# Start-up and layer hand-over reordered: second-half input preparation as an interleaved job, deferred convolution taps, and deferred second-half normalised input for the next layer

A Trainium2 kernel in Tile, reviewed for correctness before it was run.

## The reference

~~~python
import math
import jax, jax.numpy as jnp
from jax import lax
import numpy as np
D_MODEL = 1024
BATCH = 1
SEQ = 1024
DEPTH = 2
D_MIX = D_MODEL
DN_HEADS = 4
DN_HEAD_DIM = 128
DN_WIDTH = DN_HEADS * DN_HEAD_DIM
DN_CONV = 4
CHUNK = 64
SC_WIDTH = D_MIX - DN_WIDTH
SC_GROUPS = 4
SC_GROUP_DIM = SC_WIDTH // SC_GROUPS
SC_CONV = 3
D_FF = ((8 * D_MODEL + 3 * 256 - 1) // (3 * 256)) * 256
W_IN_COLS = 4 * DN_WIDTH + 2 * DN_HEADS + 3 * SC_WIDTH
EPS = 1e-6
kernel_name = 'hybrid_gdn_shortconv_swiglu'
def rms_norm(x, gain):
    xf = x.astype(jnp.float32)
    y = xf * lax.rsqrt(jnp.mean(xf * xf, axis=-1, keepdims=True) + EPS)
    return (y * gain.astype(jnp.float32)).astype(x.dtype)
def l2_normalize(x):
    return x * lax.rsqrt(jnp.sum(x * x, axis=-1, keepdims=True) + EPS)
def causal_depthwise_conv(x, w):
    K = w.shape[0]
    T = x.shape[1]
    xp = jnp.pad(x, ((0, 0), (K - 1, 0), (0, 0)))
    y = xp[:, 0:T, :] * w[0]
    for j in range(1, K):
        y = y + xp[:, j:j + T, :] * w[j]
    return y
def chunk_gated_delta_rule(q, k, v, g, beta):
    Bsz, T, H, DK = q.shape
    DV = v.shape[-1]
    C = CHUNK
    N = T // C
    q = q * (DK ** -0.5)
    def to_chunks(t):
        return t.reshape(Bsz, N, C, H, t.shape[-1]).transpose(0, 3, 1, 2, 4)
    q, k, v = to_chunks(q), to_chunks(k), to_chunks(v)
    g = jnp.cumsum(g.reshape(Bsz, N, C, H).transpose(0, 3, 1, 2), axis=-1)
    beta = beta.reshape(Bsz, N, C, H).transpose(0, 3, 1, 2)
    causal = jnp.tril(jnp.ones((C, C), dtype=bool))
    strict = jnp.tril(jnp.ones((C, C), dtype=bool), -1)
    decay = jnp.exp(jnp.where(causal, g[..., :, None] - g[..., None, :], -jnp.inf))
    k_beta = k * beta[..., None]
    v_beta = v * beta[..., None]
    lower = jnp.where(strict, jnp.einsum('bhncd,bhnmd->bhncm', k_beta, k) * decay, 0.0)
    a_mat = lower + jnp.eye(C, dtype=jnp.float32)
    rhs = jnp.concatenate([v_beta, k_beta * jnp.exp(g)[..., None]], axis=-1)
    sol = lax.linalg.triangular_solve(a_mat, rhs, left_side=True, lower=True, unit_diagonal=True)
    u, w = sol[..., :DV], sol[..., DV:]
    qk = jnp.einsum('bhncd,bhnmd->bhncm', q, k) * decay
    q_dec = q * jnp.exp(g)[..., None]
    k_dec = k * jnp.exp(g[..., -1:] - g)[..., None]
    g_last = jnp.exp(g[..., -1])
    def step(S, xs):
        qk_i, q_dec_i, k_dec_i, u_i, w_i, gl_i = xs
        v_new = u_i - jnp.einsum('bhck,bhkv->bhcv', w_i, S)
        o_i = jnp.einsum('bhck,bhkv->bhcv', q_dec_i, S) + jnp.einsum('bhcm,bhmv->bhcv', qk_i, v_new)
        S = S * gl_i[..., None, None] + jnp.einsum('bhck,bhcv->bhkv', k_dec_i, v_new)
        return S, o_i
    xs = (jnp.moveaxis(qk, 2, 0), jnp.moveaxis(q_dec, 2, 0), jnp.moveaxis(k_dec, 2, 0),
          jnp.moveaxis(u, 2, 0), jnp.moveaxis(w, 2, 0), jnp.moveaxis(g_last, 2, 0))
    S0 = jnp.zeros((Bsz, H, DK, DV), dtype=jnp.float32)
    _, o = lax.scan(step, S0, xs)
    return o.transpose(1, 0, 3, 2, 4).reshape(Bsz, T, H, DV)
def hybrid_layer(x, norm1_g, w_in, dn_conv_w, dn_a_log, dn_dt_bias, dn_norm_g,
                 sc_conv_w, sc_norm_g, w_out, norm2_g, ffn_w_gate, ffn_w_up, ffn_w_down):
    Bsz, T, _ = x.shape
    h = rms_norm(x, norm1_g)
    proj = h @ w_in
    o1 = 3 * DN_WIDTH
    o2 = o1 + DN_WIDTH
    o3 = o2 + DN_HEADS
    o4 = o3 + DN_HEADS
    qkv, z, b_in, a_in, sc_in = proj[..., :o1], proj[..., o1:o2], proj[..., o2:o3], proj[..., o3:o4], proj[..., o4:]
    qkv = jax.nn.silu(causal_depthwise_conv(qkv, dn_conv_w)).astype(jnp.float32)
    q = l2_normalize(qkv[..., :DN_WIDTH].reshape(Bsz, T, DN_HEADS, DN_HEAD_DIM))
    k = l2_normalize(qkv[..., DN_WIDTH:2 * DN_WIDTH].reshape(Bsz, T, DN_HEADS, DN_HEAD_DIM))
    v = qkv[..., 2 * DN_WIDTH:].reshape(Bsz, T, DN_HEADS, DN_HEAD_DIM)
    beta = jax.nn.sigmoid(b_in.astype(jnp.float32))
    g = -jnp.exp(dn_a_log.astype(jnp.float32)) * jax.nn.softplus(
        a_in.astype(jnp.float32) + dn_dt_bias.astype(jnp.float32))
    o_dn = chunk_gated_delta_rule(q, k, v, g, beta)
    zf = z.astype(jnp.float32).reshape(Bsz, T, DN_HEADS, DN_HEAD_DIM)
    o_dn = (o_dn * lax.rsqrt(jnp.mean(o_dn * o_dn, axis=-1, keepdims=True) + EPS)
            * dn_norm_g.astype(jnp.float32) * jax.nn.silu(zf))
    o_dn = o_dn.reshape(Bsz, T, DN_WIDTH).astype(x.dtype)
    gate_b, gate_c, hv = sc_in[..., :SC_WIDTH], sc_in[..., SC_WIDTH:2 * SC_WIDTH], sc_in[..., 2 * SC_WIDTH:]
    y = gate_b * causal_depthwise_conv(gate_c * hv, sc_conv_w)
    yf = y.astype(jnp.float32).reshape(Bsz, T, SC_GROUPS, SC_GROUP_DIM)
    yf = yf * lax.rsqrt(jnp.mean(yf * yf, axis=-1, keepdims=True) + EPS)
    o_sc = (yf * sc_norm_g.astype(jnp.float32).reshape(SC_GROUPS, SC_GROUP_DIM)).reshape(Bsz, T, SC_WIDTH).astype(x.dtype)
    x = x + jnp.concatenate([o_dn, o_sc], axis=-1) @ w_out
    h2 = rms_norm(x, norm2_g)
    x = x + (jax.nn.silu(h2 @ ffn_w_gate) * (h2 @ ffn_w_up)) @ ffn_w_down
    return x
def setup_inputs(seed: int = 0) -> dict:
    key = jax.random.key(seed)
    ks = jax.random.split(key, 16)
    f32 = jnp.float32
    def nrm(k, shape, scale):
        return jax.random.normal(k, shape, f32) * scale
    def gain(k, shape):
        return 1.0 + 0.02 * jax.random.normal(k, shape, f32)
    x = nrm(ks[0], (BATCH, SEQ, D_MODEL), 1.0)
    norm1_g = gain(ks[1], (DEPTH, D_MODEL))
    w_in = nrm(ks[2], (DEPTH, D_MODEL, W_IN_COLS), D_MODEL ** -0.5)
    dn_conv_w = nrm(ks[3], (DEPTH, DN_CONV, 3 * DN_WIDTH), DN_CONV ** -0.5)
    dn_a_log = jnp.log(jax.random.uniform(ks[4], (DEPTH, DN_HEADS), f32, 1.0, 16.0))
    dt = jnp.exp(jax.random.uniform(ks[5], (DEPTH, DN_HEADS), f32, math.log(1e-3), math.log(1e-1)))
    dn_dt_bias = dt + jnp.log(-jnp.expm1(-dt))
    dn_norm_g = gain(ks[6], (DEPTH, DN_HEAD_DIM))
    sc_conv_w = nrm(ks[7], (DEPTH, SC_CONV, SC_WIDTH), SC_CONV ** -0.5)
    sc_norm_g = gain(ks[8], (DEPTH, SC_WIDTH))
    w_out = nrm(ks[9], (DEPTH, D_MIX, D_MODEL), D_MIX ** -0.5)
    norm2_g = gain(ks[10], (DEPTH, D_MODEL))
    ffn_w_gate = nrm(ks[11], (DEPTH, D_MODEL, D_FF), D_MODEL ** -0.5)
    ffn_w_up = nrm(ks[12], (DEPTH, D_MODEL, D_FF), D_MODEL ** -0.5)
    ffn_w_down = nrm(ks[13], (DEPTH, D_FF, D_MODEL), D_FF ** -0.5)
    final_norm_g = gain(ks[14], (D_MODEL,))
    return {'x': x, 'norm1_g': norm1_g, 'w_in': w_in, 'dn_conv_w': dn_conv_w,
            'dn_a_log': dn_a_log, 'dn_dt_bias': dn_dt_bias, 'dn_norm_g': dn_norm_g,
            'sc_conv_w': sc_conv_w, 'sc_norm_g': sc_norm_g, 'w_out': w_out,
            'norm2_g': norm2_g, 'ffn_w_gate': ffn_w_gate, 'ffn_w_up': ffn_w_up,
            'ffn_w_down': ffn_w_down, 'final_norm_g': final_norm_g}
def reference(x, norm1_g, w_in, dn_conv_w, dn_a_log, dn_dt_bias, dn_norm_g, sc_conv_w,
              sc_norm_g, w_out, norm2_g, ffn_w_gate, ffn_w_up, ffn_w_down, final_norm_g):
    for l in range(DEPTH):
        x = hybrid_layer(x, norm1_g[l], w_in[l], dn_conv_w[l], dn_a_log[l], dn_dt_bias[l],
                         dn_norm_g[l], sc_conv_w[l], sc_norm_g[l], w_out[l], norm2_g[l],
                         ffn_w_gate[l], ffn_w_up[l], ffn_w_down[l])
    return rms_norm(x, final_norm_g)
_drawn_inputs = setup_inputs
def setup_inputs(seed=0):
    import zlib
    import numpy as np
    out = dict(_drawn_inputs(seed))
    spreads = {}
    factors = {'dn_norm_g': 5.197, 'sc_norm_g': 3.296, 'norm2_g': 3.07, 'final_norm_g': 2.871}
    for name, (base, spread) in spreads.items():
        noise = np.random.default_rng([zlib.crc32(name.encode()), seed]).standard_normal(out[name].shape)
        drawn = base * np.exp(spread * noise) if base else spread * noise
        out[name] = __import__('jax').numpy.asarray(drawn.astype(out[name].dtype))
    for name, factor in factors.items():
        out[name] = (out[name] * factor).astype(out[name].dtype)
    return out
~~~

## The kernel before

This version passed the check below.

Parts that the change does not touch are left out, as marked.

~~~python
from contextlib import ExitStack
import concourse.bass as bass
import concourse.tile as tile
from concourse import mybir
from concourse.masks import make_identity
from concourse._compat import with_exitstack
F32 = mybir.dt.float32
F32R = mybir.dt.float32r
I32 = mybir.dt.int32
AF = mybir.ActivationFunctionType
ALU = mybir.AluOpType
AX = mybir.AxisListType
PSUM = bass.MemoryType.PSUM
DRAM = bass.MemoryType.DRAM
P = 128
T = 1024
D = 1024
KD = D // P
HALF = 512
NH = 4
NC = T // P
DFF = 2816
NF = DFF // P
EPS = 1e-6
BASE = 32
LAG, TOK_LAG, SC_LAG, INV_LAG, GATE_LAG = 6, 36, 30, 110, 30
NHB = 32
QORD = ("P1", "P6", "P5", "P2", "P7", "P3", "P4")
ADDS = {"P1": (0,), "P6": (), "P5": (1, 3), "P2": (0,), "P7": (2, 3), "P3": (1,), "P4": (2,)}
BANKS = ("ch0", "ch1", "o0", "o1", "mm", "mm", "aux", "fx")
BT = {"P1": [("h", "h")] * 4, "P2": [("h", "h")] * 4, "P6": [("h", "h")] * 4, "P5": [("h", "h")] * 4,
# ... lines 32 to 34 left out
STG = ("pre", "h", "pre", "h", "pre", "h")
GJ = 3
NG = 3
# ... lines 38 to 41 left out
def tile_hybrid(ctx, tc, x, norm1_g, w_in, dn_conv_w, dn_a_log, dn_dt_bias, dn_norm_g,
# ... lines 43 to 45 left out
    V, S, G, PE = nc.vector, nc.scalar, nc.gpsimd, nc.tensor
    dma = nc.sync.dma_start
    DEPTH = norm1_g.shape[0]
    const = ctx.enter_context(tc.tile_pool(name="const", bufs=1))
    ring = ctx.enter_context(tc.tile_pool(name="ring", bufs=4))
    hpool = ctx.enter_context(tc.tile_pool(name="hpool", bufs=NHB))
    wp = ctx.enter_context(tc.tile_pool(name="wp", bufs=1))
    prep_ = ctx.enter_context(tc.tile_pool(name="prep", bufs=3))
    sm = ctx.enter_context(tc.tile_pool(name="sm", bufs=2))
    pp = ctx.enter_context(tc.tile_pool(name="pp", bufs=1, space=PSUM))
    SB = {"y": 2, "z": 4, "k": 4, "q": 4, "row": 2, "eta": 1, "sqp": 1, "kdec": 4, "v2": 4, "U": 4, "A": 4,
          "Y": 4, "ub": 1, "yb": 1, "rr0": 1, "rr1": 1}
    PB = {"tb": 1, "X": 1, "R": 2, "vn0": 1, "vn1": 1, "St": 6}
    phase = [None]
    PS = {"mm": 2, "fx": 1, "aux": 1, "ch0": 1, "ch1": 1, "o0": 1, "o1": 1}
    def sb(tag, name, shape=(P, HALF), dt=F32):
        if tag == "h":
            return hpool.tile([P, HALF], dt, tag=tag, name=name)
        if tag == "pre":
            t = prep_.tile([P, 16 + HALF], dt, tag=tag, name=name)
            return t[0:shape[0], 0:shape[-1]] if len(shape) == 2 else t[:, 0:HALF].rearrange("p (c i) -> p c i", i=shape[-1])
        if tag in PB:
            return phase[0].tile(list(shape), dt, tag=tag, bufs=PB[tag], name=name)
        return wp.tile(list(shape), dt, tag=tag, bufs=SB[tag], name=name)
    def pad_phase():
        G.memset(phase[0].tile([P, 16], F32, tag="pad16", bufs=1, name="pad16"), 0.0)
    def ps_(tag, name, shape=(P, HALF)):
        return pp.tile(list(shape), F32, tag=tag, bufs=PS[tag], name=name)
    dram = ctx.enter_context(tc.tile_pool(name="dram", bufs=1, space=DRAM))
    ident = const.tile([P, P], F32, name="ident")
    make_identity(nc, ident)
    ones1 = const.tile([P, 1], F32, name="ones1")
    G.memset(ones1, 1.0)
    tri = const.tile([P, P], F32, name="tri")
# ... lines 80 to 84 left out
    cst1 = const.tile([P, n_st1], F32, name="cst1")
    cst2 = const.tile([P, n_st2], F32, name="cst2")
    alog = const.tile([P, DEPTH, NH], F32, name="alog")
    dtb = const.tile([P, DEPTH, NH], F32, name="dtb")
    def c_norm1(l, k):
        return cst1[:, l * 8 + k:l * 8 + k + 1]
    def c_norm2(l, k):
        o = DEPTH * 8 + l * 8 + k
        return cst1[:, o:o + 1]
    def c_conv(l, j, c):
        o = DEPTH * 16 + l * 48 + j * 12 + c
        return cst1[:, o:o + 1]
# ... lines 97 to 102 left out
    xd = dram.tile([P, KD, T], F32, name="xd")
    od = [[dram.tile([P, HALF], F32, name=f"od{k}_{h}") for h in range(2)] for k in range(KD)]
    gd = dram.tile([32, P], F32, name="gd")
    USZ = 129 * 128
    ud = [dram.tile([4 * 129, 128], F32, name=f"ud{i}") for i in range(NH)]
    yd = [dram.tile([4 * 129, 128], F32, name=f"yd{i}") for i in range(NH)]
    wd = [dram.tile([4 * 129, 128], F32, name=f"wd{i}") for i in range(NH)]
    rd = dram.tile([32, P], F32, name="rd")
    hsd = [{q: dram.tile([P, HALF], F32, name=f"hs{p}_{q}") for q in (QORD if p < NG * GJ else QORD[:1] + QORD[3:4] + QORD[5:])}
           for p in range(NF // 2)]
    NB = P // BASE
# ... lines 114 to 117 left out
    def rsqrt(xin, shape, name, stream):
        y = sm.tile(shape, F32, tag=f"rs_y_{stream}", bufs=2, name=f"y_{name}")
        t = sm.tile(shape, F32, tag=f"rs_t_{stream}", bufs=1, name=f"t_{name}")
        h = sm.tile(shape, F32, tag=f"rs_h_{stream}", bufs=1, name=f"h_{name}")
# ... lines 122 to 133 left out
    def split_w(view, name, kd=KD, w=P, eng=None, tags=None):
        raw = ring.tile([P, kd, w], F32, tag="raw", bufs=3, name=f"raw_{name}")
        dma(raw, view)
        return split_raw(raw, name, eng, tags)
    turn = [None]
    def w_pair(shape, name):
        if turn[0] is not None:
            turn[0] = (turn[0] + 1) % 4
            if turn[0] == 3:
                ts = [phase[0].tile([P, D], F32R, tag=f"w{p}4", bufs=1, name=f"{p}_{name}") for p in ("hi", "lo")]
                return [t[:, :shape[1] * shape[2]].rearrange("p (k c) -> p k c", c=shape[2]) for t in ts]
        return [ring.tile(shape, F32R, tag=f"w{p}", bufs=3, name=f"{p}_{name}") for p in ("hi", "lo")]
    def split_raw(raw, name, eng=None, tags=None):
        if tags:
            hi, lo = [sb(t, f"{p}_{name}", list(raw.shape), F32R) for t, p in zip(tags, ("hi", "lo"))]
        else:
            hi, lo = w_pair(list(raw.shape), name)
        S.copy(hi, raw)
        (eng or V).tensor_tensor(lo, raw, hi.bitcast(F32), ALU.subtract)
        return hi, lo
    last_mm = [None]
    def mm3(ps, w, m, n, tick=None):
        for k in range(n):
            for i, j in ((0, 0), (0, 1), (1, 0)):
                last_mm[0] = PE.matmul(ps, lhsT=w(k)[i], rhs=m(k)[j], start=k + i + j == 0, stop=k + i == n).ins
                if tick:
                    tick()
    def hpair(name, k):
        return [hpool.tile([P, HALF], F32R, tag="h", name=f"h{p}_{name}_{k}") for p in ("hi", "lo")]
    def row_r(ssq, name, stream="n"):
        m = sm.tile([P, 4], F32, tag="rr", bufs=2, name=f"rr_{name}")
        V.tensor_scalar(m, ssq, 1.0 / D, EPS, ALU.mult, ALU.add)
        y = sm.tile([P, 4], F32, tag="rowr", bufs=4, name=f"rowr_{name}")
        V.tensor_copy(y, rsqrt(m, [P, 4], name, stream))
        return y
    def make_h(xs, r, gain, bc, name):
        for c in range(4):
            PE.matmul(bc[:, c * P:(c + 1) * P], lhsT=r[:, c:c + 1].broadcast_to([P, P]), rhs=ident,
                      start=True, stop=True)
        res = []
        for k in range(KD):
            hi, lo = hpair(name, k)
            t = sb("z", f"ht_{name}_{k}")
            V.scalar_tensor_tensor(t, xs(k), gain(k), bc, ALU.mult, ALU.mult)
            S.copy(hi, t)
            (G if k % 2 else V).tensor_tensor(lo, t, hi.bitcast(F32), ALU.subtract)
            res.append((hi, lo))
        return res
    def wsl(w):
        return lambda k: (w[0][:, k, :], w[1][:, k, :])
    XT0 = ["U", "row", "U", "eta", "U", "row", "U", "sqp"]
    XT1 = ["Y"] * 4 + ["A"] * 4
    pre_w = {}
    def w_in_tile(l, c0, name, w=P):
        key = (l, name)
        if key not in pre_w:
            pre_w[key] = split_w(w_in[l][:, c0:c0 + w].rearrange("(k p) c -> p k c", p=P), name, w=w)
        return pre_w.pop(key)
    def w_in_early(l):
        raw = sm.tile([P, KD, 8], F32, tag="ba_raw", bufs=1, name=f"raw_ba{l}")
        dma(raw, w_in[l][:, 2048:2056].rearrange("(k p) c -> p k c", p=P))
        raws = []
        for c0, name, eng in ((512, f"k{l}_0", V), (0, f"q{l}_0", G), (1024, f"v{l}_0", G)):
            t = ring.tile([P, KD, P], F32, tag="raw", bufs=3, name=f"raw_{name}")
            dma(t, w_in[l][:, c0:c0 + P].rearrange("(k p) c -> p k c", p=P))
            raws.append((t, name, eng))
        def split():
            both = sm.tile([P, KD, 16], F32R, tag="w_ba", bufs=1, name=f"w_ba{l}")
            S.copy(both[:, :, 0:8], raw)
            G.tensor_tensor(both[:, :, 8:16], raw, both[:, :, 0:8].bitcast(F32), ALU.subtract)
            pre_w[l, "ba"] = both
            for t, name, eng in raws:
                pre_w[l, name] = split_raw(t, name, eng)
        return split
    st1 = sb("rr0", "st1", (n_st1, P))
    st2 = sb("rr1", "st2", (n_st2, P))
    xts = []
    for c in range(4):
        xt = sb(("ub", "yb")[c], f"xt_{c}", (P, D)) if c < 2 else \
            ring.tile([P, D], F32, tag=("whi", "wlo")[c - 2], bufs=3, name=f"xt_{c}")
        dma(xt, x[0, c * P:(c + 1) * P, :])
        xts.append(xt)
    dma(st1[0:DEPTH * 8, :], norm1_g.rearrange("l (k p) -> (l k) p", p=P))
    dma(st1[DEPTH * 8:DEPTH * 16, :], norm2_g.rearrange("l (k p) -> (l k) p", p=P))
    dma(st1[DEPTH * 16:, :], dn_conv_w.rearrange("l j (c p) -> (l j c) p", p=P))
    dma(st2[0:DEPTH, :], dn_norm_g)
    dma(st2[DEPTH:DEPTH * 13, :], sc_conv_w.rearrange("l j (c p) -> (l j c) p", p=P))
    dma(st2[DEPTH * 13:DEPTH * 17, :], sc_norm_g.rearrange("l (c p) -> (l c) p", p=P))
    dma(st2[DEPTH * 17:, :], final_norm_g.rearrange("(k p) -> k p", p=P))
    split_early = w_in_early(0)
    dma(alog, bass.AP(dn_a_log.tensor, dn_a_log.offset, [[0, P], [NH, DEPTH], [1, NH]]))
    dma(dtb, bass.AP(dn_dt_bias.tensor, dn_dt_bias.offset, [[0, P], [NH, DEPTH], [1, NH]]))
    xp = [[None, None] for _ in range(4)]
    for c in range(4):
        for kk in range(2):
            xp[c][kk] = sb(("k", "q")[kk], f"xp_{c}_{kk}")
            dma(xp[c][kk], x[0, HALF + c * P:HALF + (c + 1) * P, kk * HALF:(kk + 1) * HALF])
    XTB = ("ch0", "ch1", "o0", "o1")
    xT = [[sb(XT0[k], f"xT0_{k}") for k in range(KD)], [sb(XT1[k], f"xT1_{k}") for k in range(KD)]]
    ss = sm.tile([P, 4], F32, tag="ss0", name="ss0")
    s2x = sm.tile([P, 4, 2], F32, tag="ss1", bufs=1, name="ss1_0")
    for c, xt in enumerate(xts):
        for kk in range(2):
            sq = sb("v2", f"sq0_{c}_{kk}")
            S.activation(sq, xt[:, kk * HALF:(kk + 1) * HALF], AF.Square, accum_out=s2x[:, c, kk:kk + 1])
        for kk in range(2):
            ps = ps_(XTB[(c * 2 + kk) % 4], f"xtp_{c}_{kk}", (P, 4, P))
            for k in range(4):
                PE.transpose(ps[:, k, :], xt[:, (kk * 4 + k) * P:(kk * 4 + k + 1) * P], ident)
            if c == 3 and kk == 0:
                V.tensor_tensor(ss, s2x[:, :, 0], s2x[:, :, 1], ALU.add)
                r = row_r(ss, "n1_0_0")
            for k in range(4):
                V.tensor_copy(xT[0][kk * 4 + k][:, c * P:(c + 1) * P], ps[:, k, :])
    for st, cst, n in ((st1, cst1, n_st1), (st2, cst2, n_st2)):
        ps = ps_("aux", "cps")
        PE.transpose(ps[:, :n], st, ident[:n, :n])
        V.tensor_copy(cst, ps[:, :n])
    split_early()
    h0 = make_h(lambda k: xT[0][k], r, lambda k: c_norm1(0, k), ps_("fx", "bc_n1_0_0"), "n1_0_0")
    for k in range(KD):
        dma(xd[:, k, 0:HALF], xT[0][k])
    def x_half1():
        s2x = sm.tile([P, 4, 2], F32, tag="ss1", bufs=1, name="ss1_1")
        for c in range(4):
            for kk in range(2):
                sq = sb("v2", f"sq1_{c}_{kk}")
                S.activation(sq, xp[c][kk], AF.Square, accum_out=s2x[:, c, kk:kk + 1])
                ps = ps_(XTB[(c * 2 + kk) % 4], f"xtp1_{c}_{kk}", (P, 4, P))
                for k in range(4):
                    PE.transpose(ps[:, k, :], xp[c][kk][:, k * P:(k + 1) * P], ident)
                for k in range(4):
                    (V.tensor_copy if kk else S.copy)(xT[1][kk * 4 + k][:, c * P:(c + 1) * P], ps[:, k, :])
        ss = sm.tile([P, 4], F32, tag="ss0", name="ss0_1")
        V.tensor_tensor(ss, s2x[:, :, 0], s2x[:, :, 1], ALU.add)
        r = row_r(ss, "n1_0_1")
        h = make_h(lambda k: xT[1][k], r, lambda k: c_norm1(0, k), ps_("fx", "bc_n1_0_1"), "n1_0_1")
        for k in range(KD):
            dma(xd[:, k, HALF:], xT[1][k])
        return h
    h1 = None
    S.activation(alog, alog, AF.Exp)
    zero = sb("kdec", "zero", (P, 4, P))
    G.memset(zero, 0.0)
    for t in yd + wd:
        dma(full_ap(t), zero)
    for l in range(DEPTH):
        with tc.tile_pool(name=f"mixer{l}", bufs=1, side="right") as phase[0]:
            w_l = w_in[l]
            hs = [h0, h1]
            sh4 = [P, 4, P]
            def aux(name, shape=(P, HALF)):
                return ps_("aux", name, shape)
            def fx(name, shape=(P, HALF)):
                return ps_("fx", name, shape)
            def bank(tag):
                return lambda name, shape: ps_(tag, name, shape)
            def wcols(c0, n=P):
                return w_l[:, c0:c0 + n].rearrange("(k p) c -> p k c", p=P)
            beta = sm.tile([P, NC, NH], F32, tag="beta", name=f"beta{l}", bufs=1)
            gcum = sm.tile([P, NC, NH], F32, tag="gcum", name=f"gcum{l}", bufs=1)
            neta = sm.tile([P, NC, NH], F32, tag="neta", name=f"neta{l}", bufs=1)
            ngl = sm.tile([P, NC, NH], F32, tag="ngl", name=f"ngl{l}", bufs=1)
            def ba():
                nm = f"{l}"
                wba = pre_w.pop((l, "ba"))
                tp2 = fx(f"ba_tp{nm}", (P, NC, 16))
                for half in range(2):
                    ps = ps_("mm", f"ba_ps{nm}_{half}", (16, HALF))
                    for k in range(KD):
                        for p in range(2):
                            PE.matmul(ps, lhsT=wba[:, k, :], rhs=hs[half][k][p], start=k + p == 0, stop=k + p == KD)
                    rows = sb("z", f"ba_rows{nm}_{half}", (16, HALF))
                    S.copy(rows, ps)
                    for c in range(4):
                        PE.transpose(tp2[:, half * 4 + c, :], rows[:, c * P:(c + 1) * P], ident[:16, :16])
                tph = sm.tile([P, NC, 8], F32, tag="ba_tph", bufs=1, name=f"ba_tph{nm}")
                tp = sm.tile([P, NC, 8], F32, tag="ba_tp", bufs=1, name=f"ba_tps{nm}")
# ... lines 312 to 314 left out
                def st(tag):
                    return sm.tile(sh, F32, tag=f"ba_{tag}", bufs=1, name=f"{tag}{nm}")
                e = st("e")
                V.tensor_scalar(e, tp[:, :, 0:NH], -87.0, None, ALU.max)
                S.activation(e, e, AF.Exp, scale=-1.0)
                V.tensor_scalar(e, e, 1.0, None, ALU.add)
                V.reciprocal(beta, e)
                y, w, s, s2, p_ = st("y"), st("w"), st("s"), st("e"), st("p")
                V.tensor_tensor(y, tp[:, :, NH:], dtb[:, l:l + 1, :].broadcast_to(sh), ALU.add)
                S.activation(w, y, AF.Abs)
                S.activation(w, w, AF.Exp, scale=-1.0)
                V.tensor_scalar(s, w, 2.0, None, ALU.add)
                V.reciprocal(s, s)
# ... lines 328 to 335 left out
                V.scalar_tensor_tensor(y, y, -1.0, alog[:, l:l + 1, :].broadcast_to(sh), ALU.mult, ALU.mult)
                gps = fx(f"gps{nm}")
                PE.matmul(gps[:, :32], lhsT=tri, rhs=y.rearrange("p c h -> p (c h)"), start=True, stop=True)
                V.tensor_copy(gcum, gps[:, :32].rearrange("p (c h) -> p c h", h=NH))
                gtp = fx(f"gtp{nm}", (32, HALF))
                PE.transpose(gtp[:, :P], gcum.rearrange("p c h -> p (c h)"), ident)
                grow = sm.tile([32, P], F32, tag="grow", bufs=1, name=f"grow{nm}")
                V.tensor_copy(grow, gtp[:, :P])
# ... lines 344 to 346 left out
                V.tensor_scalar(neta, neta, -1.0, None, ALU.mult)
            jobs = []
            def spawn(gen, lag=0):
                jobs.append([lag, gen])
            def move(job):
                with tc.issue_after(last_mm[0]):
                    try:
                        job[0] = next(job[1])
                    except StopIteration:
                        jobs.remove(job)
            def tick():
                for job in list(jobs):
                    job[0] -= 1
                    if job[0] <= 0:
                        move(job)
            def drain():
                while jobs:
                    move(min(jobs, key=lambda j: j[0]))
            def proj(w, half, name):
                ps = ps_("mm", f"ps_{name}")
                mm3(ps, wsl(w), lambda k: hs[half][k], KD, tick)
                return ps
            halos = {}
            def halo_of(key):
                if key not in halos:
                    halos[key] = sm.tile([P, 3], F32, tag=f"halo{key}", bufs=1, name=f"halo{key}_{l}")
                return halos[key]
            def conv_silu(ps, chan, key, half, dst, name):
                halo = halo_of(key)
                pre = sb("pre", f"pre_{name}", (P, 3 + HALF))
                if half == 0:
                    G.memset(pre[:, 0:3], 0.0)
                else:
                    V.tensor_copy(pre[:, 0:3], halo)
                S.copy(pre[:, 3:], ps)
                y = sb("y", f"y_{name}")
                S.activation(y, ps, AF.Copy, scale=c_conv(l, 3, chan))
                if half == 0:
                    V.tensor_copy(halo, pre[:, HALF:HALF + 3])
                for j in range(3):
                    V.scalar_tensor_tensor(y, pre[:, j:j + HALF], c_conv(l, j, chan), y, ALU.mult, ALU.add)
                th = pre[:, 0:HALF]
                S.activation(th, y, AF.Tanh, scale=0.5)
                V.scalar_tensor_tensor(dst, th, 1.0, y, ALU.add, ALU.mult)
            units = {}
            kvq_w = {}
            def kvq(hd, half, ty):
                c0, ch = {"k": (512, 4), "q": (0, 0), "v": (1024, 8)}[ty]
                if (hd, ty) not in kvq_w:
                    kvq_w[hd, ty] = w_in_tile(l, c0 + hd * P, f"{ty}{l}_{hd}")
                nm = f"{ty}{l}_{hd}_{half}"
                ps = proj(kvq_w[hd, ty], half, nm)
                dst = sb({"v": "z"}.get(ty, ty), f"{ty}T_{nm}")
                conv_silu(ps, ch + hd, f"c{ty}{hd}", half, dst, nm)
                units.setdefault((hd, half), {})[ty] = dst
            def sumsq(ps, dst, nm):
                sq = sb("sqp", f"sq{nm}", sh4)
                for c in range(4):
                    S.activation(sq[:, c, :], ps[:, c, :], AF.Square, accum_out=dst[:, c:c + 1])
            def transposed(src, nm, bank):
                t = bank(nm, sh4)
                for c in range(4):
                    PE.transpose(t[:, c, :], src[:, c * P:(c + 1) * P], ident)
                return t
            def s8(tag, nm, bufs=2, n=8):
                return sm.tile([P, n], F32, tag=f"d_{tag}", bufs=bufs, name=f"{tag}_{nm}")
            def key_tok(hd, half):
                nm = f"{l}_{hd}_{half}"
                u, ss = units[hd, half], stat(hd)["ss"]
                ktok = transposed(u["k"], f"ktok_{nm}", aux)
                u["kdec"] = sb("kdec", f"kdec_{nm}", sh4)
                S.copy(u["kdec"], ktok)
                sumsq(ktok, ss[:, half * 4:half * 4 + 4], f"k_{nm}")
            def query_tok(hd, half):
                nm = f"{l}_{hd}_{half}"
                qtok = transposed(units[hd, half]["q"], f"qtok_{nm}", fx)
                sumsq(qtok, stat(hd)["ss"][:, 8 + half * 4:12 + half * 4], f"q_{nm}")
            stats_of = {}
# ... lines 425 to 460 left out
            def gram(hd, half, slot):
# ... lines 462 to 466 left out
                U = sb("U", f"U_{nm}", sh4)
                A = sb("A", f"A_{nm}", sh4)
# ... lines 469 to 488 left out
            def invert(g):
                B = BASE
# ... lines 491 to 510 left out
            def merge(hd, half, slot):
                nm = f"{l}_{hd}_{half}"
                U = units[hd, half]["U"]
                Y = sb("Y", f"Y_{nm}", sh4)
                X = sb("X", f"X_{nm}", (P, 4, 64))
# ... lines 516 to 523 left out
                R = sb("R", f"R32_{nm}", (P, 4, 32))
# ... lines 525 to 541 left out
                R = sb("R", f"R64_{nm}", (P, 4, 64))
# ... lines 543 to 611 left out
            def zproj(hd, half, w):
# ... lines 613 to 616 left out
                z = sb("z", f"z_{nm}")
                V.scalar_tensor_tensor(z, th, 1.0, ps, ALU.add, ALU.mult)
                units[hd, half]["z"] = z
                gate(hd, half)
            def gate(hd, half):
                u = units[hd, half]
                if "on" not in u or "z" not in u or "gated" in u:
                    return
                u["gated"] = True
                z = u["z"]
                ot = transposed(u["on"].rearrange("p c i -> p (c i)"), f"ot_{l}_{hd}_{half}", aux)
                V.tensor_tensor(z, ot.rearrange("p c i -> p (c i)"), z, ALU.mult)
                dma(od[hd][half][:], z)
            sc_m = sm.tile([P, 4, NC], F32, tag="s_m", bufs=1, name=f"m_sc{l}")
            def sconv(g):
                w = [split_w(wcols(c0 + g * P), f"{t}sc{l}_{g}") for t, c0 in (("c", 2568), ("h", 3080), ("b", 2056))]
                for half in range(2):
                    nm = f"sc{l}_{g}_{half}"
                    pre = sb("pre", f"pre_{nm}", (P, 3 + HALF))
                    halo = halo_of(f"s{g}")
                    if half == 0:
                        G.memset(pre[:, 0:2], 0.0)
                    else:
                        V.tensor_copy(pre[:, 0:2], halo[:, 0:2])
                    m = pre[:, 2:2 + HALF]
                    S.copy(m, proj(w[0], half, f"c{nm}"))
                    V.tensor_tensor(m, proj(w[1], half, f"h{nm}"), m, ALU.mult)
                    if half == 0:
                        V.tensor_copy(halo[:, 0:2], pre[:, HALF:HALF + 2])
                    y = sb("y", f"y_{nm}")
                    S.activation(y, m, AF.Copy, scale=c_sconv(l, 2, g))
                    for j in range(2):
                        V.scalar_tensor_tensor(y, pre[:, j:j + HALF], c_sconv(l, j, g), y, ALU.mult, ALU.add)
                    V.tensor_tensor(y, proj(w[2], half, f"b{nm}"), y, ALU.mult)
                    dma(od[4 + g][half][:], y)
                    def stats_job(y=y, half=half, nm=nm):
                        sumsq(transposed(y, f"sp_{nm}", fx), sc_m[:, g, half * 4:half * 4 + 4], f"_{nm}")
                        yield from ()
                    spawn(stats_job(), SC_LAG)
            def sc_norm():
                nm = f"sc{l}"
                m = sc_m.rearrange("p g c -> p (g c)")
                V.tensor_scalar(m, m, 1.0 / P, EPS, ALU.mult, ALU.add)
                r = rsqrt(m, [P, 32], f"r_{nm}", "s")
                yield 16
                rp = fx(f"rt_{nm}", (32, HALF))
                PE.transpose(rp[:, :P], r, ident)
                rrow = sm.tile([32, P], F32, tag="grow", bufs=1, name=f"rrow_{nm}")
                V.tensor_copy(rrow, rp[:, :P])
                dma(rd[:], rrow)
            def call(fn, *args):
                fn(*args)
                yield from ()
            def head(hd, group):
                order = [(ty, half) for half in range(2) for ty in "kqv"] if hd == 0 else \
                    [(ty, half) for ty in "kqv" for half in range(2)]
                for ty, half in order:
                    if hd == 0 and (ty, half) == ("k", 1):
                        if l == 0:
                            hs[1] = x_half1()
                        ba()
                        decay(0, 0)
                    if ty == "v" and hd + half > 0:
                        decay(hd, half)
                    kvq(hd, half, ty)
                    if ty == "k":
                        spawn(call(key_tok, hd, half), TOK_LAG)
                    elif ty == "q":
                        spawn(call(query_tok, hd, half), TOK_LAG)
                def finish():
                    head_stats(hd)
                    yield 16
                    for half in range(2):
                        gram(hd, half, (hd % 2) * 2 + half)
                        yield 12
                    for half in range(2):
                        value_tok(hd, half)
                        yield 8
                    if group is not None:
                        spawn(group, 0)
                spawn(finish(), TOK_LAG)
            def group(g):
                yield 12
                invert(g)
                yield INV_LAG
                for half in range(2):
                    for hd in (2 * g, 2 * g + 1):
                        yield from merge(hd, half, (hd % 2) * 2 + half)
                    yield LAG
                    yield from chain(g, half)
            head(0, None)
            head(1, group(0))
# ... lines 709 to 715 left out
            for g in range(1, 4):
                sconv(g)
            spawn(sc_norm(), SC_LAG + 4)
            w = [split_w(wcols(1536 + hd * P), f"z{l}_{hd}") for hd in (2, 3)]
            for half in range(2):
# ... lines 721 to 724 left out
        with tc.tile_pool(name=f"ffn{l}", bufs=1, side="right") as phase[0]:
            last_layer = l + 1 == DEPTH
            turn[0] = 3
            def accum_sq(acc, src, d, name):
                if d == 0:
                    S.activation(acc[0], src, AF.Square)
                    return
                sq = sb("z", f"sq_{name}")
                S.activation(sq, src, AF.Square)
                if d + 1 < KD:
                    V.tensor_tensor(acc[0], acc[0], sq, ALU.add)
                else:
                    acc.append(sq)
            def psx(name, shape=(P, HALF)):
                return ps_("fx", name, shape)
            def stats(acc, name):
# ... lines 741 to 745 left out
            def split(src, tags, name, eng=V):
                res = []
                for tag, p in zip(tags, ("hi", "lo")):
                    nm = f"{p}_{name}"
                    res.append(hpool.tile([P, HALF], F32R, tag="h", name=nm) if tag == "h"
# ... lines 751 to 754 left out
            B = {q: [] for q in QORD}
            cnt = [0, 0, 0]
            class Weights:
# ... lines 758 to 766 left out
                def load(self, i):
                    self.m.append(ring.tile([P, 2 * self.nj, P], F32, tag="raw", bufs=3, name=f"m{i}_{self.name}"))
# ... lines 769 to 809 left out
            SGT = ("U", "U", "eta", "sqp")
            HDT = ("Y", "Y", "A", "A")
# ... lines 812 to 964 left out
            NP = NF // 2
# ... lines 966 to 984 left out
            def load_x(dp):
                for d in (2 * dp, 2 * dp + 1):
                    for half in range(2):
                        xT[half][d] = sb((XT0, XT1)[half][d], f"xT{l}_{half}_{d}")
                        dma(xT[half][d], xd[:, d, half * HALF:(half + 1) * HALF])
            def xs(k, half, xT=xT):
                return xT[half][k]
            def dn_view(g, dp):
                rows = slice(g * GJ * 2 * P, (g + 1) * GJ * 2 * P)
                return lambda i: ffn_w_down[l][rows, (2 * dp + i) * P:(2 * dp + i + 1) * P].rearrange(
                    "(k p) c -> p k c", p=P)
            u2 = [None] * 4
            tail = list(range(NG * GJ * 2, NF))
            hid = {}
            def tail_half(half):
                for m in tail:
                    t = staged(hsd[m // 2][("P1", "P2", "P4", "P3")[half * 2 + m % 2]], f"ft{l}_{half}_{m}")
                    hid[half, m] = split(t, (("k", "q"), ("kdec", "v2"))[m % 2] if half else ("h", "h"), f"f{l}_{half}_{m}")
            def dn_w(n):
                return Weights(dn_view(n // 4, n % 4), GJ, f"d{l}_{n // 4}_{n % 4}").rest()
# ... lines 1005 to 1007 left out
            for g in range(NG):
                for dp in range(4):
                    n = g * 4 + dp
                    nm = f"d{l}_{g}_{dp}"
                    if n + 2 < NG * 4:
                        ws.append(dn_w(n + 2))
                    if n < 3:
                        load_x(n + 1)
                    if n == NG * 4 - 1:
                        tail_half(0)
                    for q in QORD:
                        ps = prod(q, ws[n], Bd, GJ, nm)
                        if q == "P1" and g == 0:
                            u2[dp] = sb("z", f"u2_{nm}")
                            S.copy(u2[dp], ps)
                        elif q in ("P1", "P6"):
                            V.tensor_tensor(u2[dp], u2[dp], ps, ALU.add)
                        for o in ADDS[q]:
                            t = xs(2 * dp + o // 2, o % 2)
                            V.tensor_tensor(t, ps, t, ALU.add)
                        if dp == 3 and g + 1 < NG:
                            bprep(g + 1, q, nxt)
                    if g + 1 == NG:
                        for o in (1, 2, 3):
                            t = xs(2 * dp + o // 2, o % 2)
                            G.tensor_tensor(t, t, u2[dp], ALU.add)
                if g + 1 < NG:
                    Bd, nxt = nxt, {}
            def end(half, acc):
                nonlocal h0, h1
                r = stats(acc[half], f"n1_{l + 1}_{half}")
                if not last_layer:
                    for k in range(KD):
                        dma(xd[:, k, half * HALF:(half + 1) * HALF], xs(k, half))
                    if half == 0:
                        turn[0] = None
                        w_in_early(l + 1)()
                    h = make_h(lambda k: xs(k, half), r, lambda k: c_norm1(l + 1, k),
                               psx(f"bc1_{l + 1}_{half}"), f"n1_{l + 1}_{half}")
                    if half == 0:
                        h0 = h
                    else:
                        h1 = h
                    return
                for c in range(4):
                    ts_ = slice(half * HALF + c * P, half * HALF + (c + 1) * P)
                    tl = slice(c * P, (c + 1) * P)
                    xt = ring.tile([P, D], F32, tag="raw", bufs=3, name=f"xo_{half}_{c}")
                    for kk in range(2):
                        ps = ps_(("ch0", "ch1", "o0", "o1")[(c * 2 + kk) % 4], f"fp_{half}_{c}_{kk}", (P, 4, P))
                        for k in range(4):
                            PE.transpose(ps[:, k, :], xg[half][kk * 4 + k][:, tl], ident)
                        xo, pf = xt[:, kk * HALF:(kk + 1) * HALF], ps.rearrange("p k i -> p (k i)")
                        if kk:
                            S.activation(xo, pf, AF.Copy, scale=r[:, c:c + 1])
                        else:
                            V.tensor_scalar(xo, pf, r[:, c:c + 1], None, ALU.mult)
                    dma(out[0, ts_, :], xt)
            tail_half(1)
            wdn = [split_w(ffn_w_down[l][m * P:(m + 1) * P, :].rearrange("p (k c) -> p k c", c=P), f"d{l}_{m}",
                           tags=None if m > tail[0] else ("ub", "yb")) for m in tail]
            acc = [[sb("pre", f"acc1_{l}_{h}")] for h in range(2)]
            xg = [[], []]
            for half in range(2):
                for d in range(KD):
                    ps = ps_(("mm", "mm", "aux", "ch0", "ch1", "o0", "o1")[cnt[2] % 7], f"pd{l}_{d}_{half}")
                    cnt[2] += 1
                    mm3(ps, lambda i: (wdn[i][0][:, d, :], wdn[i][1][:, d, :]), lambda i: hid[half, tail[i]], len(tail))
                    V.tensor_tensor(xs(d, half), ps, xs(d, half), ALU.add)
                    accum_sq(acc[half], xs(d, half), d, f"1_{l}_{half}_{d}")
                    if last_layer:
                        t = hpool.tile([P, HALF], F32, tag="h", name=f"xg_{half}_{d}")
                        S.activation(t, xs(d, half), AF.Copy, scale=cst2[:, DEPTH * 17 + d:DEPTH * 17 + d + 1])
                        xg[half].append(t)
                end(half, acc)
            pad_phase()
_INS = ['x', 'norm1_g', 'w_in', 'dn_conv_w', 'dn_a_log', 'dn_dt_bias', 'dn_norm_g', 'sc_conv_w',
        'sc_norm_g', 'w_out', 'norm2_g', 'ffn_w_gate', 'ffn_w_up', 'ffn_w_down', 'final_norm_g']
_OUTS = [((1, 1024, 1024), 'float32')]
def kernel(**inputs):
# ... lines 1088 to 1094 left out
    for name in _INS:
        a = _np.ascontiguousarray(inputs[name])
        arrays[f"in_{name}_dram"] = a
        args.append(nc.dram_tensor(f"in_{name}_dram", a.shape, _mybir.dt.from_np(a.dtype), kind="ExternalInput").ap())
    for i, (shape, dtype) in enumerate(_OUTS):
        dt = _mybir.dt.from_np(_np.dtype(dtype))
        args.append(nc.dram_tensor(f"out_{i}_dram", shape, dt, kind="ExternalOutput").ap())
    with _tile.TileContext(nc) as tc:
        tile_hybrid(tc, *args)
    r = _run(nc, [arrays], core_ids=[0])
# ... lines 1105 to 1107 left out
~~~

## The change

The change shortens the idle stretches at the start of each mixer. In layer 0 the transposes, statistics and normalisation of the second half of x become a generator that runs between the first projections' matmuls, and the k and q convolution taps wait until that generator is done. At the hand-over to layer 1, the normalised tiles of half 1 are built only after the first k projection has been issued, so that TensorE can begin on half 0. Early weight loads and splits are moved ahead of small constants that are needed later.

~~~diff
--- before.py
+++ after.py
@@ -189,22 +189,22 @@
         if key not in pre_w:
             pre_w[key] = split_w(w_in[l][:, c0:c0 + w].rearrange("(k p) c -> p k c", p=P), name, w=w)
         return pre_w.pop(key)
     def w_in_early(l):
-        raw = sm.tile([P, KD, 8], F32, tag="ba_raw", bufs=1, name=f"raw_ba{l}")
-        dma(raw, w_in[l][:, 2048:2056].rearrange("(k p) c -> p k c", p=P))
         raws = []
         for c0, name, eng in ((512, f"k{l}_0", V), (0, f"q{l}_0", G), (1024, f"v{l}_0", G)):
             t = ring.tile([P, KD, P], F32, tag="raw", bufs=3, name=f"raw_{name}")
             dma(t, w_in[l][:, c0:c0 + P].rearrange("(k p) c -> p k c", p=P))
             raws.append((t, name, eng))
+        raw = sm.tile([P, KD, 8], F32, tag="ba_raw", bufs=1, name=f"raw_ba{l}")
+        dma(raw, w_in[l][:, 2048:2056].rearrange("(k p) c -> p k c", p=P))
         def split():
+            for t, name, eng in raws:
+                pre_w[l, name] = split_raw(t, name, eng)
             both = sm.tile([P, KD, 16], F32R, tag="w_ba", bufs=1, name=f"w_ba{l}")
             S.copy(both[:, :, 0:8], raw)
             G.tensor_tensor(both[:, :, 8:16], raw, both[:, :, 0:8].bitcast(F32), ALU.subtract)
             pre_w[l, "ba"] = both
-            for t, name, eng in raws:
-                pre_w[l, name] = split_raw(t, name, eng)
         return split
     st1 = sb("rr0", "st1", (n_st1, P))
     st2 = sb("rr1", "st2", (n_st2, P))
     xts = []
@@ -215,13 +215,13 @@
         xts.append(xt)
     dma(st1[0:DEPTH * 8, :], norm1_g.rearrange("l (k p) -> (l k) p", p=P))
     dma(st1[DEPTH * 8:DEPTH * 16, :], norm2_g.rearrange("l (k p) -> (l k) p", p=P))
     dma(st1[DEPTH * 16:, :], dn_conv_w.rearrange("l j (c p) -> (l j c) p", p=P))
+    split_early = w_in_early(0)
     dma(st2[0:DEPTH, :], dn_norm_g)
     dma(st2[DEPTH:DEPTH * 13, :], sc_conv_w.rearrange("l j (c p) -> (l j c) p", p=P))
     dma(st2[DEPTH * 13:DEPTH * 17, :], sc_norm_g.rearrange("l (c p) -> (l c) p", p=P))
     dma(st2[DEPTH * 17:, :], final_norm_g.rearrange("(k p) -> k p", p=P))
-    split_early = w_in_early(0)
     dma(alog, bass.AP(dn_a_log.tensor, dn_a_log.offset, [[0, P], [NH, DEPTH], [1, NH]]))
     dma(dtb, bass.AP(dn_dt_bias.tensor, dn_dt_bias.offset, [[0, P], [NH, DEPTH], [1, NH]]))
     xp = [[None, None] for _ in range(4)]
     for c in range(4):
@@ -244,34 +244,38 @@
                 V.tensor_tensor(ss, s2x[:, :, 0], s2x[:, :, 1], ALU.add)
                 r = row_r(ss, "n1_0_0")
             for k in range(4):
                 V.tensor_copy(xT[0][kk * 4 + k][:, c * P:(c + 1) * P], ps[:, k, :])
-    for st, cst, n in ((st1, cst1, n_st1), (st2, cst2, n_st2)):
+    def columns(st, cst, n):
         ps = ps_("aux", "cps")
         PE.transpose(ps[:, :n], st, ident[:n, :n])
         V.tensor_copy(cst, ps[:, :n])
+    columns(st1, cst1, n_st1)
     split_early()
     h0 = make_h(lambda k: xT[0][k], r, lambda k: c_norm1(0, k), ps_("fx", "bc_n1_0_0"), "n1_0_0")
     for k in range(KD):
         dma(xd[:, k, 0:HALF], xT[0][k])
     def x_half1():
+        nonlocal h1
+        columns(st2, cst2, n_st2)
+        yield 6
         s2x = sm.tile([P, 4, 2], F32, tag="ss1", bufs=1, name="ss1_1")
-        for c in range(4):
-            for kk in range(2):
-                sq = sb("v2", f"sq1_{c}_{kk}")
-                S.activation(sq, xp[c][kk], AF.Square, accum_out=s2x[:, c, kk:kk + 1])
-                ps = ps_(XTB[(c * 2 + kk) % 4], f"xtp1_{c}_{kk}", (P, 4, P))
-                for k in range(4):
-                    PE.transpose(ps[:, k, :], xp[c][kk][:, k * P:(k + 1) * P], ident)
-                for k in range(4):
-                    (V.tensor_copy if kk else S.copy)(xT[1][kk * 4 + k][:, c * P:(c + 1) * P], ps[:, k, :])
+        for k in range(KD):
+            kk, c_ = k // 4, k % 4
+            sq = sb("v2", f"sq1_{k}")
+            S.activation(sq, xp[c_][kk], AF.Square, accum_out=s2x[:, c_, kk:kk + 1])
+            ps = ps_(XTB[k % 4], f"xtp1_{k}", (P, 4, P))
+            for c in range(4):
+                PE.transpose(ps[:, c, :], xp[c][kk][:, c_ * P:(c_ + 1) * P], ident)
+            S.copy(xT[1][k], ps.rearrange("p c i -> p (c i)"))
+            yield 4
         ss = sm.tile([P, 4], F32, tag="ss0", name="ss0_1")
         V.tensor_tensor(ss, s2x[:, :, 0], s2x[:, :, 1], ALU.add)
         r = row_r(ss, "n1_0_1")
-        h = make_h(lambda k: xT[1][k], r, lambda k: c_norm1(0, k), ps_("fx", "bc_n1_0_1"), "n1_0_1")
+        yield 10
+        h1 = make_h(lambda k: xT[1][k], r, lambda k: c_norm1(0, k), ps_("fx", "bc_n1_0_1"), "n1_0_1")
         for k in range(KD):
             dma(xd[:, k, HALF:], xT[1][k])
-        return h
     h1 = None
     S.activation(alog, alog, AF.Exp)
     zero = sb("kdec", "zero", (P, 4, P))
     G.memset(zero, 0.0)
@@ -382,13 +386,15 @@
                 y = sb("y", f"y_{name}")
                 S.activation(y, ps, AF.Copy, scale=c_conv(l, 3, chan))
                 if half == 0:
                     V.tensor_copy(halo, pre[:, HALF:HALF + 3])
-                for j in range(3):
-                    V.scalar_tensor_tensor(y, pre[:, j:j + HALF], c_conv(l, j, chan), y, ALU.mult, ALU.add)
-                th = pre[:, 0:HALF]
-                S.activation(th, y, AF.Tanh, scale=0.5)
-                V.scalar_tensor_tensor(dst, th, 1.0, y, ALU.add, ALU.mult)
+                def taps():
+                    for j in range(3):
+                        V.scalar_tensor_tensor(y, pre[:, j:j + HALF], c_conv(l, j, chan), y, ALU.mult, ALU.add)
+                    th = pre[:, 0:HALF]
+                    S.activation(th, y, AF.Tanh, scale=0.5)
+                    V.scalar_tensor_tensor(dst, th, 1.0, y, ALU.add, ALU.mult)
+                return taps
             units = {}
             kvq_w = {}
             def kvq(hd, half, ty):
                 c0, ch = {"k": (512, 4), "q": (0, 0), "v": (1024, 8)}[ty]
@@ -396,10 +402,10 @@
                     kvq_w[hd, ty] = w_in_tile(l, c0 + hd * P, f"{ty}{l}_{hd}")
                 nm = f"{ty}{l}_{hd}_{half}"
                 ps = proj(kvq_w[hd, ty], half, nm)
                 dst = sb({"v": "z"}.get(ty, ty), f"{ty}T_{nm}")
-                conv_silu(ps, ch + hd, f"c{ty}{hd}", half, dst, nm)
                 units.setdefault((hd, half), {})[ty] = dst
+                return conv_silu(ps, ch + hd, f"c{ty}{hd}", half, dst, nm)
             def sumsq(ps, dst, nm):
                 sq = sb("sqp", f"sq{nm}", sh4)
                 for c in range(4):
                     S.activation(sq[:, c, :], ps[:, c, :], AF.Square, accum_out=dst[:, c:c + 1])
@@ -669,17 +675,37 @@
                 yield from ()
             def head(hd, group):
                 order = [(ty, half) for half in range(2) for ty in "kqv"] if hd == 0 else \
                     [(ty, half) for ty in "kqv" for half in range(2)]
+                late = []
+                if (l, hd) == (0, 0):
+                    spawn(x_half1(), 8)
                 for ty, half in order:
+                    first = hd + half == 0
                     if hd == 0 and (ty, half) == ("k", 1):
                         if l == 0:
-                            hs[1] = x_half1()
+                            while jobs and jobs[0][1].gi_code.co_name == "x_half1":
+                                move(jobs[0])
+                            hs[1] = h1
                         ba()
                         decay(0, 0)
                     if ty == "v" and hd + half > 0:
                         decay(hd, half)
-                    kvq(hd, half, ty)
+                    taps = kvq(hd, half, ty)
+                    if (l, first, ty) == (0, True, "v"):
+                        while jobs and jobs[0][1].gi_code.co_name == "x_half1":
+                            move(jobs[0])
+                    if l == 0 and first and ty != "v":
+                        late.append((taps, key_tok if ty == "k" else query_tok))
+                        continue
+                    for t, job in late:
+                        t()
+                        spawn(call(job, hd, half), LAG)
+                    late = []
+                    taps()
+                    if l and first and ty == "k":
+                        with tc.issue_after(last_mm[0]):
+                            hs[1] = h1()
                     if ty == "k":
                         spawn(call(key_tok, hd, half), TOK_LAG)
                     elif ty == "q":
                         spawn(call(query_tok, hd, half), TOK_LAG)
@@ -1041,12 +1067,13 @@
                         dma(xd[:, k, half * HALF:(half + 1) * HALF], xs(k, half))
                     if half == 0:
                         turn[0] = None
                         w_in_early(l + 1)()
-                    h = make_h(lambda k: xs(k, half), r, lambda k: c_norm1(l + 1, k),
-                               psx(f"bc1_{l + 1}_{half}"), f"n1_{l + 1}_{half}")
+                    def h():
+                        return make_h(lambda k: xs(k, half), r, lambda k: c_norm1(l + 1, k),
+                                      ps_("fx", f"bc1_{l + 1}_{half}"), f"n1_{l + 1}_{half}")
                     if half == 0:
-                        h0 = h
+                        h0 = h()
                     else:
                         h1 = h
                     return
                 for c in range(4):
~~~

## The check

The check is the build for the chip, then a run in the instruction-level simulator with its race detector on. The run must end, and the outputs must be finite and agree with the reference within bounds. The ways it can end:

A. it passes
B. a data race: two accesses to the same memory (SBUF, PSUM or DRAM) that nothing orders, a PSUM bank conflict among them
C. a semaphore race: a wait that different increments can meet, or an increment or clear that is not ordered with a wait and can change what the wait sees
D. deadlock or hang: instructions wait on each other for ever, whether the build finds the cycle, the simulator stops, or the run times out
E. NaN or inf turns up in an output or on the way
F. wrong values: finite, but they differ from the reference by more than the check allows
G. a read of memory that was never written or still holds another tile's data, or an access out of bounds
H. the build refuses the kernel: no space, an operand or instruction that the hardware rules do not allow, or a check of the builder such as low-precision accumulation
I. the chip stops the program with an error

## The review, before the run

**Job schedule, layer 0.** `spawn(x_half1(), 8)` runs against 24 ticks per `proj`.
- In the k projection, tick 8 runs `columns(st2, ...)`, and ticks 14, 18 and 22 run blocks 0 to 2.
- In the q projection, ticks 2, 6, 10, 14 and 18 run blocks 3 to 7, and tick 22 runs `row_r`.
- In the v projection, tick 8 runs `make_h` and sets `h1`.

So `hs[1] = h1` at ("k", 1) finds a list. The `while ... co_name == "x_half1"` loops have nothing left to move. `last_mm[0]` is set before every `move`.

**New transposes.** With `kk, c_ = k // 4, k % 4`, `ps[:, c, :]` holds feature block k for token block c, which is the layout of `xT[1][k]`. The eight squares cover every (`c_`, `kk`) of `s2x`. Safe.

**Slots of k and q.** All four slots of each tag hold `xp`. `kT` and `qT` are first written in `taps`, traced after the transposes that free `xp`. Those transposes follow only k and q matmuls through `issue_after`. No cycle.

**Slots of y (2) and pre (3).** `y_k` and `y_q` stay live while `y_v` wants a third slot. `y_v` waits for `taps` of k, which needs a k slot, which needs blocks 0 to 3. None of these depends on v, so ready work can pass it. The three `pre` tiles just fit.

**PSUM.** `mm` has two slots. `ps_k` is freed by `S.copy(pre[:, 3:], ps)` and the Copy activation, neither deferred, so `ps_v` gets a bank. `fx`, `aux` and the `XTB` banks turn over through tracked reads. Tile orders the accesses, so no race or bank conflict is visible.

**h pool.** 16 + 16 tiles fit `NHB = 32` in both layers.

**cst2.** It is written at tick 8, before the traced uses of `c_sconv` and the other gains in later work. Safe.

**Weight order.** `w_in_early` still loads and splits the same tiles under the same keys. Safe.

**Deferred h1 for layer 1: least trusted.** `end` now stores a function: `h1 = h`. Its body is `make_h(lambda k: xs(k, half), r, lambda k: c_norm1(l + 1, k), ...)`. The head calls it under `if l and first and ty == "k"`, which is in layer 1.

What it captures:
- `half` and `r` are locals of that `end` call, so they keep their values.
- `xs` is still layer 0's function, because the next definition comes in layer 1's FFN. Its `xT=xT` default fixes the tiles. The tiles are in `wp` under tags Y and A, and the shown mixer code writes those tags only later.
- `l` is the loop variable of `tile_hybrid`, and Python looks it up at the call. The closure was made with l = 0, but it runs with l = 1.

`c_norm1(l + 1, k)` therefore becomes `c_norm1(2, k)`, which returns `cst1[:, 16 + k:17 + k]`. With DEPTH = 2, `norm1_g` fills columns 0 to 15. `c_norm2(0, k)` starts at `DEPTH * 8` = 16. Half 1 of layer 1 is thus scaled by `norm2_g[0]` instead of `norm1_g[1]`.

The columns are written and in bounds, so neither the simulator nor the builder objects. The tile names become `n1_2_1`, which is harmless. Half 0 is right because `h0 = h()` runs at once with l = 0.

Size of the error: `setup_inputs` multiplies `norm2_g` by 3.07 and leaves `norm1_g` near 1. All projections of tokens 512 to 1023 in layer 1 come out about three times too large. The l2 norm hides part of this for q and k, apart from the silu. The sigmoid for beta, the softplus decay, v, z and the short convolution do not cancel it. The change is of order one in the second half of the output, and it stays finite.

Chances: A 3%, B 1%, C 1%, D 4%, E 1%, F 87%, G 2%, H 1%, I 0%.

Forecast: F.

## The result

The version gave wrong values.

~~~text
output 0 (1, 1024, 1024): relative error 4.623e-01 (under 2e-2 is asked for); farthest at (0, 981, 650): 6.223110198974609 for -3.082287549972534
~~~

## Why

The fault is in the `else` path of `end`, where `h1 = h` stores a function in place of the tiles it used to store. The function's body is `make_h(lambda k: xs(k, half), r, lambda k: c_norm1(l + 1, k), ...)`. Its name `l` is the loop variable of `for l in range(DEPTH)` in `tile_hybrid`, and Python looks it up when the function runs.

The order of events in the builder is as follows.
1. With l = 0, `end(0, acc)` runs `h0 = h()` at once, so half 0 is scaled by `c_norm1(1, k)`, which is right.
2. Still with l = 0, `end(1, acc)` stores the function and returns.
3. The loop moves on to l = 1. In `head`, the line `if l and first and ty == "k"` leads to `hs[1] = h1()`.
4. The gain is now `c_norm1(2, k)`, which returns `cst1[:, l * 8 + k:l * 8 + k + 1]` with 2 for the layer: column 16 + k.

With DEPTH = 2, `norm1_g` fills rows 0 to 15 of `st1`. The line `dma(st1[DEPTH * 8:DEPTH * 16, :], norm2_g...)` fills rows 16 to 31. Columns 16 to 23 are therefore `norm2_g[0]`. Half 1 of layer 1 is normalised with `norm2_g[0]` where `norm1_g[1]` belongs.

The column is written and in bounds, so no memory or ordering check has anything to report. `norm2_g` is multiplied by 3.07 in `setup_inputs`, while `norm1_g` stays near 1. The mixer input of tokens 512 to 1023 in layer 1 is about three times too large.

The l2 normalisation cancels part of that for q and k, the rms norm over each short-convolution group removes most of it there, and the rms norm of `o_dn` removes part of it for v, but nothing cancels it in beta, the decay or z. The result is finite and wrong by a large amount.

The tool's message fits. The relative error is 0.4623 against 2e-2, and the farthest element is at token 981, in half 1. The model is causal, so tokens 0 to 511 should be untouched by this fault.

The other captured names are sound. `half` and `r` belong to that call of `end`. `xs` is not redefined before layer 1's FFN.

No repair is shown. The smallest one is to fix the layer when the function is made: `def h(l=l):` in place of `def h():` (not run). Both callers pass no argument, so half 1 would read `c_norm1(1, k)` as half 0 does. This removes the wrong read itself and keeps the deferral. Calling the function inside `end` for both halves, and dropping `hs[1] = h1()` in `head`, would also restore the gain, but would give up the deferral at the hand-over (not run).

The layer 0 generator, the delayed taps, the block order of the transposes and the earlier weight loads have no part in this arithmetic.

The evidence does not settle whether the fault accounts for all of the error. Only one output position is printed, the definition of the relative error is not printed, and no run with the repair exists.

## On a chip

It would do the same harm on a chip: the wrong column address is fixed when the program is built, so half 1 of layer 1 would be scaled by `norm2_g[0]` with no error raised. This rests on the kernel's code; no chip run is shown.

## The review in hindsight

The forecast was right, and the deciding step was listing the variables the deferred function captures and asking when each is looked up. The review separated `half` and `r` from the loop variable: "The closure was made with l = 0, but it runs with l = 1." It then turned `c_norm1(2, k)` into column numbers and found `norm2_g[0]` there, which ruled out an out-of-bounds read or NaN and left finite wrong values.

The factor 3.07 from `setup_inputs` made an error far above the bound likely. The review named v and the short convolution among the parts that do not cancel it, which was too strong: the rms norms after them remove part of it for v and most of it in the short convolution. Beta, the decay and z still carry the forecast. The prediction that the second half of the output would be hit agrees with token 981. The run reached the final comparison, which fits the review's claim that the build and the schedule have no deadlock; it does not separately test the values that the other changed areas produce.

## What to carry to other kernels

When a change turns a value computed on the spot into a function called later, list each free name in its body and work out that name's value at the call. A loop variable that has moved on gives a valid but different index; in a packed table of constants that index can land in the neighbouring parameter, where bounds and ordering checks stay silent. Bind such names when the function is made, and check the printed error position against the part of the output that the deferred value feeds.
